# A change to a kernel

A Trainium2 kernel in raw Bass. Each change is traced through the code before it is run; then its result is given, and at the end why.

## The inputs

From the reference program:

~~~python
D_MODEL = 1024
BATCH = 1
SEQ = 128
DEPTH = 2
DEC_BATCH = 1
DEC_SEQ = 256
PAST_LEN = 128
GRID_W = 64
EPS = 1e-6
NEG_BIG = -1e30
ATTN_QBLK = 128
A_HEADS = 4
A_DIM = 32
ROPE_BASE = 10000.0
B_HEADS = 4
B_DK = 64
B_DV = 64
B_CHUNK = 32
C_HEADS = 4
C_DIM = 64
NA_WIN_H = 8
NA_WIN_W = 16
NA_QW = 16
NA_KW = NA_QW + NA_WIN_W
D_GROUPS = 4
D_GROUP_DIM = 64
A_W = A_HEADS * 2 * A_DIM
B_KW = B_HEADS * B_DK
B_VW = B_HEADS * B_DV
C_W = C_HEADS * C_DIM
D_W = D_GROUPS * D_GROUP_DIM
MIX_W = A_W + B_VW + C_W + D_W
PROJ_SPLITS = (A_W, A_W, A_W, B_KW, B_KW, B_KW, B_VW, B_VW, C_W, C_W, C_W, D_W)
PROJ_W = 3 * A_W + 3 * B_KW + 2 * B_VW + 3 * C_W + D_W
N_EXPERTS = 16
N_GROUPS = 4
TOP_K = 2
D_EXPERT = 512
kernel_name = "hybrid_dit_prefix_step"
_drawn_inputs = setup_inputs
def setup_inputs(seed: int = 0) -> dict:
    key = jax.random.key(seed)
    ks = jax.random.split(key, 26)
    f32 = jnp.float32
    nrm = lambda k, shape, s: jax.random.normal(k, shape, f32) * s
    return {
        "x_prompt": nrm(ks[0], (BATCH, SEQ, D_MODEL), 1.0),
        "x_sample": nrm(ks[1], (DEC_BATCH, DEC_SEQ, D_MODEL), 1.0),
        "cache_diff_k": nrm(ks[2], (DEC_BATCH, DEPTH, A_HEADS, PAST_LEN, 2 * A_DIM), 1.0),
        "cache_diff_v": nrm(ks[3], (DEC_BATCH, DEPTH, A_HEADS, PAST_LEN, 2 * A_DIM), 1.0),
        "cache_na_k": nrm(ks[4], (DEC_BATCH, DEPTH, C_HEADS, PAST_LEN, C_DIM), 1.0),
        "cache_na_v": nrm(ks[5], (DEC_BATCH, DEPTH, C_HEADS, PAST_LEN, C_DIM), 1.0),
        "state_hgrn": nrm(ks[6], (DEC_BATCH, DEPTH, 2, B_HEADS, B_DK, B_DV), 0.5),
        "c": nrm(ks[7], (DEC_BATCH, D_MODEL), 1.0),
        "c_ctx": nrm(ks[8], (D_MODEL,), 1.0),
        "norm1_g": 1.0 + nrm(ks[9], (DEPTH, D_MODEL), 0.05),
        "norm2_g": 1.0 + nrm(ks[10], (DEPTH, D_MODEL), 0.05),
        "ada_w": nrm(ks[11], (DEPTH, D_MODEL, 6 * D_MODEL), 0.5 * D_MODEL ** -0.5),
        "ada_b": nrm(ks[12], (DEPTH, 6 * D_MODEL), 0.02),
        "w_in": nrm(ks[13], (DEPTH, D_MODEL, PROJ_W), D_MODEL ** -0.5),
        "w_out": nrm(ks[14], (DEPTH, MIX_W, D_MODEL), MIX_W ** -0.5),
        "diff_lambda": nrm(ks[15], (DEPTH, 4, A_DIM), 0.1),
        "diff_subln_g": 1.0 + nrm(ks[16], (DEPTH, 2 * A_DIM), 0.05),
        "hgrn_lb_logits": nrm(ks[17], (DEPTH, 2, B_KW), 0.5),
        "hgrn_norm_g": 1.0 + nrm(ks[18], (DEPTH, B_DV), 0.05),
        "na_rpb": nrm(ks[19], (DEPTH, C_HEADS, 2 * NA_WIN_H - 1, 2 * NA_WIN_W - 1), 0.5),
        "router_w": nrm(ks[20], (D_MODEL, N_EXPERTS), D_MODEL ** -0.5),
        "router_b": nrm(ks[21], (N_EXPERTS,), 0.01),
        "moe_w_gate": nrm(ks[22], (DEPTH, N_EXPERTS, D_MODEL, D_EXPERT), D_MODEL ** -0.5),
        "moe_w_up": nrm(ks[23], (DEPTH, N_EXPERTS, D_MODEL, D_EXPERT), D_MODEL ** -0.5),
        "moe_w_down": nrm(ks[24], (DEPTH, N_EXPERTS, D_EXPERT, D_MODEL), D_EXPERT ** -0.5),
        "final_norm_g": 1.0 + nrm(ks[25], (D_MODEL,), 0.05),
    }
def setup_inputs(seed=0):
    import zlib
    import numpy as np
    out = dict(_drawn_inputs(seed))
    spreads = {}
    factors = {'state_hgrn': 8.0, 'hgrn_norm_g': 4.049}
    for name, (base, spread) in spreads.items():
        noise = np.random.default_rng([zlib.crc32(name.encode()), seed]).standard_normal(out[name].shape)
        drawn = base * np.exp(spread * noise) if base else spread * noise
        out[name] = __import__('jax').numpy.asarray(drawn.astype(out[name].dtype))
    for name, factor in factors.items():
        out[name] = (out[name] * factor).astype(out[name].dtype)
    return out
~~~

## The kernel

This version passes the check below. Parts that the changes do not touch are left out, as marked.

~~~python
import math
from contextlib import ExitStack
import numpy as np
import concourse.bass as bass
from concourse import mybir
F32 = mybir.dt.float32
U32 = mybir.dt.uint32
ALU = mybir.AluOpType
ACT = mybir.ActivationFunctionType
AX = mybir.AxisListType.X
P = 128
D = 1024
KC = D // P
L = 2
NT = 3
T = NT * P
H = 4
HP = 2
GRID_W = 64
# ... lines 20 to 24 left out
SLOTS = 4
BLK = 4096
LEVELS = [64, 32, 16, 8, 4, 2, 1]
NLEV = len(LEVELS)
# ... lines 29 to 31 left out
RPB_H, RPB_W = 15, 31
RPER = 2 * GRID_W - 1
ADA_FIRST = [0, 1, 2, 3]
# ... lines 35 to 43 left out
PRE = [[("ada", 0, j) for j in ADA_FIRST if l == 0] + [("win", l, j) for j in WIN_ORDER]
       + [("ada", m, j) for m, j in BETWEEN[l]] + [("wout", l, j) for j in range(2)] for l in range(L)]
# ... lines 46 to 49 left out
ATT = ([("A", 0, h) for h in range(H)] + [("C", 0, h) for h in range(H)]
       + [(m, t, h) for m in "AC" for t in (1, 2) for h in range(H)])
# ... lines 52 to 57 left out
def filler_jobs(l, at):
    n = filler(l, at)
# ... lines 60 to 63 left out
def filler(l, at):
    kind, i = at
# ... lines 66 to 69 left out
def pipelined(blocks):
    jobs = []
    for n, (l, j) in enumerate(blocks):
        jobs += [("row", l, j)] + ([("mod", *blocks[n - 1])] if n else [])
    return jobs + [("mod", *blocks[-1])]
def b_jobs(l, n):
    u, h2 = n // 2, n % 2
    jobs = [("kd", l, u)] if h2 == 0 else []
    jobs += [("gram", l, u, h2, g) for g in range(4)] + ([("kv", l, u)] if h2 == 0 else [])
    return jobs + filler_jobs(l, ("B", n))
def layer_jobs(l):
    jobs = pipelined([(0, j) for j in ADA_FIRST]) if l == 0 else []
    jobs += [("hT", 2 * l, k) for k in range(KC)]
    jobs += [("bq", l, 0), ("bq", l, 1)] + [("av", l, t) for t in range(NT)]
    jobs += [("z", l, d, hp) for d in range(2) for hp in range(HP)]
    jobs += [("bvg", l, t) for t in range(NT)] + [("aqk", l, t) for t in range(NT)]
    jobs += b_jobs(l, 0) + b_jobs(l, 1) + [("cq", l, hp) for hp in range(HP)]
    jobs += b_jobs(l, 2) + b_jobs(l, 3) + [("ck", l, hp) for hp in range(HP)] + b_jobs(l, 4) + b_jobs(l, 5)
    jobs += [("cvdu", l, 0), ("cvdu", l, 1)] + b_jobs(l, 6) + b_jobs(l, 7) + [("cvdu", l, 2)]
    jobs += [("du", l, c, w) for c in range(2) for w in range(2)] + [("dy", l, c) for c in range(2)]
    jobs += [("cc", l), ("nk", l)]
    for n in range(NSLOT_PROJ, BSLOTS):
        jobs += b_jobs(l, n)
    jobs += [("bo", l, t, h2) for t in range(NT) for h2 in range(2)]
    jobs += [("aT", l, w, hp) for w in range(2) for hp in range(HP)]
    for i in range(len(ATT) + 3):
        if i < len(ATT):
            jobs += [("sc", l, i, m) for m in range(2 if ATT[i][0] == "A" else 1)]
        if 0 <= i - 2 < len(ATT):
            jobs += [("pT", l, i - 2)]
        if i >= 3:
# ... lines 101 to 107 stand in the diff
    return jobs
def place_jobs():
    place, n, uses = {}, 0, [0] * BANKS
    for l in range(L):
# ... lines 112 to 120 left out
def hybrid_step(nc, x_prompt, x_sample, cache_diff_k, cache_diff_v, cache_na_k, cache_na_v, state_hgrn, ada_w, ada_b,
                w_in, w_out, diff_lambda, diff_subln_g, hgrn_norm_g, router_w, router_b, moe_w_gate, moe_w_up,
                moe_w_down, final_norm_g, params, rpb_pad, consts, masks, slots0, outs):
    y_prompt, y_sample, new_diff_k, new_diff_v, new_na_k, new_na_v, new_state = outs
    place = place_jobs()
    with ExitStack() as ctx:
        def sb(name, shape, dt=F32):
            return ctx.enter_context(nc.sbuf_tensor(name, shape, dt))
        def sem(name):
            return ctx.enter_context(nc.semaphore(name))
        ring = sb("ring", [P, SLOTS, BLK])
        x = sb("x", [P, NT, D])
        hT = sb("hT", [P, KC, T])
        gate = sb("gate", [P, 2, D])
        big = sb("big", [P, 7168])
# ... lines 136 to 141 left out
        bias = sb("bias", [P, H, 2, 4, GRID_W])
        cachek = sb("cachek", [P, 4, H, 64])
# ... lines 144 to 150 left out
        gsub = sb("gsub", [P, 2, L, 64])
# ... lines 152 to 161 left out
        def carve(buf, at, *shape):
            names = "abcde"[:len(shape)]
            v = buf[:, at:at + int(np.prod(shape))]
            if len(shape) == 1:
                return v
            return v.rearrange(f"p ({' '.join(names)}) -> p {' '.join(names)}", **dict(zip(names, shape)))
        def strided(v, offset, *dims):
            return bass.AP(v.tensor, v.offset + offset, [list(v.ap[0])] + [list(d) for d in dims])
        tok = carve(big, 0, NT, PTOK)
        cqT = carve(big, NT * PTOK, HP, T)
        ckT = carve(big, NT * PTOK + HP * T, HP, 4 * P)
        xn = carve(big, 0, NT, D)
        htok = carve(big, 0, NT, D)
        ybuf = carve(big, NT * D, 2, D)
        sS = carve(big, NT * D + 2 * D, FE)
        zb = carve(big, NT * D + 2 * D + FE, FE)
        yr = carve(big, 0, NT, 2, D)
        junk = carve(big, NT * D, D)
        qT = carve(bbuf, 0, HP, T)
        kT = carve(bbuf, HP * T, 2, HP, T)
        C2 = carve(bbuf, 3 * HP * T, HP, NT, 258)
        aqT = carve(bbuf, 0, HP, T)
        akT = carve(bbuf, HP * T, HP, 4 * P)
        oA = carve(bbuf, HP * T + HP * 4 * P, NT * H, 64)
        oC = carve(bbuf, HP * T + HP * 4 * P + NT * H * 64, NT * H, 64)
# ... lines 187 to 194 left out
        oB = carve(dbuf, 10 * T, NT * H, 64)
        squares = carve(mprod[:, :, :].rearrange("p a b -> p (a b)"), 0, NT * H, 64)
        xg = carve(dbuf, 0, 2, D)
        hTg = carve(dbuf, 2 * D, KC, P)
        zTg = carve(dbuf, 2 * D + KC * P, FC, P)
        mflat = mprod[:, :, :].rearrange("p a b -> p (a b)")
        diag = carve(mflat, 0, 2, 4, P)
        rows = gate[:, 0, :].rearrange("p (b n) -> p b n", b=2)
        lamt = carve(mflat, 0, L, 4, 32)
        Ud = carve(hT[:, :, :].rearrange("p a b -> p (a b)"), 0, 2, 768)
        nkout = carve(rtmp, 0, H, 64)
# ... lines 206 to 216 left out
        namask = cst(GRID_W)
# ... lines 218 to 225 left out
        par_lb = carve(par, 2 * L * KC + 48 * L, L, 4)
# ... lines 227 to 235 left out
        lbt, omlb = tmp(L, 4), tmp(L, 4)
        lam = tmp(L)
# ... lines 238 to 244 left out
        lbe = tmp(L, 4)
        lbm = tmp(4)
        lm2 = tmp(L, 2)
        lme = tmp(L, 2)
# ... lines 249 to 264 left out
        full = [sem(f"bank{b}_filled") for b in range(BANKS)]
        free = [sem(f"bank{b}_read_out") for b in range(BANKS)]
        landed = [sem(f"slot{s}_landed") for s in range(SLOTS)]
        d_x, d_const, d_par, d_row, d_out = (sem(n) for n in ("x_landed", "consts_landed", "params_landed", "rows_landed", "outputs_stored"))
# ... lines 269 to 275 stand in the diff
        sync_passed, pool_passed = sem("sync_passed"), sem("pool_passed")
        ov = [{k: sem(f"ov{l}_{k}") for k in ("weights_landed", "tensor", "vector", "scalar", "list_landed", "gathered", "stored")} for l in range(L)]
        table = nc.dram_tensor("slot_table", (NE * T, 4), U32, kind="Internal").ap()
        hrow = nc.dram_tensor("hidden_rows", (T, D), F32, kind="Internal").ap()
        yrow = nc.dram_tensor("expert_rows", (2 * T, D), F32, kind="Internal").ap()
        skew = nc.dram_tensor("skew_rows", (L * H * RPB_H, GRID_W, RPER), F32, kind="Internal").ap()
        d_cache, d_state, d_bias, d_fin = (sem(n) for n in ("cache_landed", "state_landed", "bias_landed", "final_gain_landed"))
        ch_dve, ch_act, ch_pool = (sem(n) for n in ("vector_step", "scalar_step", "pool_step"))
        s_expc, s_sc, s_lbl, s_lbe = (sem(n) for n in ("exp_c_ready", "silu_c_ready", "init_exponents_ready", "init_exps_ready"))
        s_ss, s_ms, s_ln, s_xn = (sem(n) for n in ("sumsq_ready", "meansq_ready", "rstd_guess_ready", "xnorm_ready"))
        s_mod, s_e, s_f, s_lf = (sem(n) for n in ("modulation_ready", "exp_z_ready", "forget_ready", "log_forget_ready"))
        s_q, s_diff, s_dec, s_X, s_att = (sem(n) for n in ("q_ready", "exponents_ready", "decays_ready", "operands_ready", "b_scores_ready"))
        s_rope, s_bias, s_mx, s_pr, s_w = (sem(n) for n in ("rope_done", "bias_masked", "neg_max_ready", "c_latent_probs_ready", "weights_ready"))
        s_pss, s_pln, s_post = (sem(n) for n in ("sub_meansq_ready", "sub_rstd_guess_ready", "subnorm_ready"))
        s_diag, s_sq, s_rstd = sem("gate_diagonals_ready"), sem("head_squares_ready"), sem("head_rstd_ready")
        s_x, s_rl, s_re, s_gates, s_y = (sem(n) for n in ("residual_done", "logits_ready", "router_exp_ready", "gates_ready", "result_ready"))
# ... lines 292 to 299 left out
        def ready(eng, job, i=0):
            b, nth = bank(job, i)
            eng.wait_ge(full[b], nth)
            return ps[:, b, :]
# ... lines 304 to 306 left out
        def release(eng, ins, job, i=0):
# ... lines 308 to 311 left out
        for l in range(L):
# ... lines 313 to 316 left out
            for j in range(2):
                last_job[("wout", l, j)] = ("wo", l, j, NT - 1)
        EXPERT_LAST = ["a", "u", "dn1"]
        def exponents(eng, step, l, u):
            t, hp = UNITS[u]
            c2, out = C2[:, hp, t, :], dec[u % 2]
            for n, m in enumerate(LEVELS):
# ... lines 324 to 326 left out
                step(eng.tensor_tensor(strided(out, n * 2 * P + m, [P, 2], [M, nb], [1, m]), right, ref, ALU.subtract))
                step(eng.tensor_tensor(strided(out, n * 2 * P, [P, 2], [M, nb], [1, m]), ref, left, ALU.subtract))
            at = NLEV * 2 * P
            step(eng.tensor_copy(out[:, at:at + P], c2[:, 1:129]))
            step(eng.tensor_copy(out[:, at + 3 * P:at + 4 * P], c2[:, 129:257]))
            step(eng.tensor_scalar(out[:, at + P:at + 2 * P], c2[:, 129:257], -1.0, c2[:, 257:258], ALU.mult, ALU.add))
            step(eng.tensor_scalar(out[:, at + 2 * P:at + 3 * P], c2[:, 1:129], -1.0, c2[:, 128:129], ALU.mult, ALU.add))
            eng.tensor_copy(out[:, at + 4 * P:at + 4 * P + 2], strided(c2, 128, [129, 2])).then_inc(s_diff, 1)
            eng.wait_ge(s_diff, l * len(UNITS) + u + 1)
        def gate_of(e):
            at = slice(e, e + 1) if isinstance(e, int) else bass.ds(e, 1)
# ... lines 338 to 347 left out
        def _(sp):
            sp.dma_start(par[:, :], params).then_inc(d_par, 16)
            for l in range(L):
                for i_n, (kind, m, j) in enumerate(PRE[l]):
# ... lines 352 to 357 left out
                    if kind == "ada":
                        src = ada_w[m, :, j * 512:(j + 1) * 512]
                    elif kind == "win":
                        src = w_in[l, :, j * 512:(j + 1) * 512]
                    else:
                        src = w_out[l, :, j * 512:(j + 1) * 512]
                    sp.dma_start(ring[:, n % SLOTS, :].rearrange("p (k n) -> p k n", k=KC),
                                 src.rearrange("(k p) n -> p k n", p=P)).then_inc(landed[n % SLOTS], 16)
# ... lines 366 to 368 left out
                def expert_block(e, i, q, first):
                    slot = (len(PRE[l]) + q) % SLOTS
                    if first and q < SLOTS:
                        ready(sp, last_job[PRE[l][len(PRE[l]) - SLOTS + q]])
                    else:
                        back = q - SLOTS
                        ready(sp, (EXPERT_LAST[back % 3], l), i * EXP_PER_BODY + back // 3)
                        if not first:
                            sp.wait_ge(d_par, 16)
                    src = (gview, uview, dview)[q % 3][e]
                    dst = ring[:, slot, :].rearrange("p (k n) -> p k n", k=(KC, KC, FC)[q % 3])
                    sp.dma_start(dst, src).then_inc(landed[slot], 16)
# ... lines 381 to 386 left out
                ready(sp, ("dn1", l), NE - 1)
                sp.wait_ge(s_ovt, l + 1)
                n_ov = sp.value_load(ovt[0:1, 0:1], min_val=0, max_val=MAXOV)
                with sp.If(n_ov > 0):
                    with sp.Fori(0, n_ov) as r:
                        e = sp.value_load(ovt[0:1, bass.ds(r + 1, 1)], min_val=0, max_val=NE - 1)
# ... lines 393 to 403 left out
        def _(pool):
            n_pool = [0]
            def step(ins):
                n_pool[0] += 1
                ins.then_inc(ch_pool, 1)
                pool.wait_ge(ch_pool, n_pool[0])
            pool.dma_start(const[:, :], consts).then_inc(d_const, 16)
            pool.dma_start(mflat[:, 0:L * 128], diff_lambda.rearrange('l a d -> (l a d)').partition_broadcast(P)).then_inc(d_row, 16)
            pool.dma_start(gsub[:, 0, :, :], diff_subln_g.partition_broadcast(P)).then_inc(d_row, 16)
            pool.dma_start(gsub[:, 1, :, :], hgrn_norm_g.partition_broadcast(P)).then_inc(d_row, 16)
            pool.dma_start(mk[:, :, :], masks.rearrange("p (g n) -> p g n", g=GRAM)).then_inc(d_tabs, 16)
# ... lines 415 to 421 stand in the diff
                for n, src in enumerate((cache_diff_k, cache_diff_v, cache_na_k, cache_na_v)):
                    pool.dma_start(cachek[:, n, :, :], src[0, l].rearrange("h p d -> p h d")).then_inc(d_cache, 16)
                for hp in range(HP):
# ... lines 425 to 441 stand in the diff
                    pool.wait_ge(d_st, 16 * HP * 2 * l)
                    pool.wait_ge(d_out, 16 * 4 * l)
                qk = tok[:, 1:3, 0:512]
                for t in range(2):
# ... lines 446 to 448 left out
                    sn = ropes[:, t, :].unsqueeze(1).broadcast_to([P, 16, 16])
                    step(pool.tensor_tensor(rr[:, :, :, 0], pr[:, :, :, 1], sn, ALU.mult))
                    step(pool.tensor_tensor(rr[:, :, :, 1], pr[:, :, :, 0], sn, ALU.mult))
                    step(pool.tensor_tensor(v, v, ropec[:, t, :].unsqueeze(1).broadcast_to([P, 16, 32]), ALU.mult))
                    step(pool.tensor_tensor(pr[:, :, :, 0], pr[:, :, :, 0], rr[:, :, :, 0], ALU.subtract))
                    step(pool.tensor_tensor(pr[:, :, :, 1], pr[:, :, :, 1], rr[:, :, :, 1], ALU.add))
                pool.engine_nop().then_inc(s_rope, 1)
                def later_exponents(u):
                    ready(pool, ("gram", l, u - 2, 1, 3))
# ... lines 458 to 463 stand in the diff
                                   tok[:, 0, c0:c0 + 256].rearrange("p (h d) -> p h d", h=H)).then_inc(d_out, 16)
                moved(pool, ("nk", l))
                pool.dma_start(new_na_k[0, l].rearrange("h p d -> p h d"), nkout).then_inc(d_out, 16)
                moved(pool, ("kv", l, 0))
# ... lines 468 to 472 left out
                for n, o_ in enumerate((oB, oA)):
# ... lines 474 to 483 left out
                    step(pool.tensor_tensor(o_, o_, rs[:, r0:r0 + 12].unsqueeze(2).broadcast_to([P, 12, 64]), ALU.mult))
                    ins = pool.tensor_tensor(o_, o_, gsub[:, 1 - n, l, :].unsqueeze(1).broadcast_to([P, 12, 64]), ALU.mult)
# ... lines 486 to 490 left out
                pool.dma_start(table.rearrange("(p r) w -> p (r w)", p=P), slots0[:, 0:4 * NE * NT]).then_inc(d_tab, 16)
                pool.wait_ge(d_tab, 16 * (l + 1))
                pool.wait_ge(s_pay, l + 1)
                for t in range(NT):
                    for k in range(2):
                        pool.indirect_dma_start(table, bass.IndirectOffsetOnAxis(slotu[:, t, k:k + 1], 0), pay[:, t, k, :],
                                                None).then_inc(d_slot, 16)
                pool.wait_ge(d_slot, 16 * 2 * NT * (l + 1))
                pool.dma_start(lst[:, :, :], table.rearrange("(e s) w -> s e w", e=NE)[0:CAP]).then_inc(d_lst, 16)
                pool.wait_ge(d_lst, 16 * (l + 1))
                pool.wait_ge(d_hrow, 16 * (l + 1))
                def gather(e):
                    pool.indirect_dma_start(xg[:, e % 2, :], None, hrow, bass.IndirectOffsetOnAxis(lst[:, e, 0:1], 0)).then_inc(d_g[e % 2], 16)
                gather(0)
                gather(1)
                for e in range(NE + 1):
                    if e + 2 < NE:
                        ready(pool, ("xt1", l), e)
                        gather(e + 2)
                    if e:
                        moved(pool, ("dn0", l), e - 1)
                        moved(pool, ("dn1", l), e - 1)
                        pool.indirect_dma_start(yrow, bass.IndirectOffsetOnAxis(lst[:, e - 1, 1:2], 0), ybuf[:, (e - 1) % 2, :], None,
# ... lines 514 to 517 left out
                with pool.If(n_ov > 0):
                    for b in range(2):
                        pool.wait_ge(d_sc[b], 16 * (NE // 2) * (l + 1))
                    with pool.Fori(0, n_ov) as r:
                        row = pool.value_load(ovt[0:1, bass.ds(r + (1 + MAXOV), 1)], min_val=0, max_val=(NE - 1) * T + 2 * CAP)
                        pool.dma_start(lsto[:, :], table[bass.ds(row, CAP)]).then_inc(o_["list_landed"], 16)
                        pool.wait_ge(o_["list_landed"], 16 * r + 16)
                        pool.sem_inc(pool_passed, 1)
                        pool.indirect_dma_start(xg[:, 0, :], None, hrow, bass.IndirectOffsetOnAxis(lsto[:, 0:1], 0)).then_inc(o_["gathered"], 16)
                        pool.wait_ge(o_["vector"], 4 * r + 4)
                        pool.sem_inc(pool_passed, 1)
                        pool.indirect_dma_start(yrow, bass.IndirectOffsetOnAxis(lsto[:, 1:2], 0), ybuf[:, 0, :], None,
                                                bounds_check=2 * T - 1, oob_is_err=False).then_inc(o_["stored"], 16)
                        pool.wait_ge(o_["stored"], 16 * r + 16)
                        pool.sem_inc(pool_passed, 1)
# ... lines 533 to 540 stand in the diff
        def _(act):
            n_act = [0]
            def step(ins):
                n_act[0] += 1
                ins.then_inc(ch_act, 1)
                act.wait_ge(ch_act, n_act[0])
            def rstd_guess(a, b, s_in, n_in, s_done):
                act.wait_ge(s_in, n_in)
# ... lines 549 to 559 stand in the diff
                    else:
                        ins.then_inc(s_ss, 1)
                rstd_guess(0, NT, s_ms, n + 1, s_ln)
            def gate_copy(l, which):
                for s in range(2):
                    for b in range(2):
                        p = ready(act, ("gbc", l, which, s, b))
                        release(act, act.activation(gate[:, s, b * 512:(b + 1) * 512], p, ACT.Copy), ("gbc", l, which, s, b))
            def row_copy(blocks, n):
                if n >= 2:
                    ready(act, ("mod", *blocks[n - 2]))
                copy_out(rows[:, n % 2, :], ("row", *blocks[n]), 512)
            def modulate(l, which):
                act.wait_ge(s_mod, 2 * l + which + 1)
                for k in range(1, KC, 2):
                    job = ("hT", 2 * l + which, k)
                    p = ready(act, job)
                    for s, (a, b) in enumerate(((0, P), (P, T))):
                        ins = act.activation(hT[:, k, a:b], p[:, a:b], ACT.Identity, scale=A1[:, which, k, s:s + 1],
                                             bias=modv[:, l, 3 * KC * which + k, s:s + 1])
# ... lines 580 to 582 left out
            def copy_out(dst, job, cols=None, src=None):
                p = ready(act, job)
                release(act, act.activation(dst, p[:, 0:cols] if src is None else src(p), ACT.Copy), job)
            act.dma_start(x[:, 0, :], x_prompt[0]).then_inc(d_x, 16)
# ... lines 587 to 602 stand in the diff
                for t in range(NT):
                    copy_out(tok[:, t, AV:AV + 256], ("av", l, t), 256)
                for d in range(2):
                    for hp in range(HP):
                        moved(act, ("z", l, d, hp))
                act.activation(E, Z, ACT.Exp, scale=-1.0).then_inc(s_e, 1)
                for t in range(NT):
                    p = ready(act, ("bvg", l, t))
# ... lines 611 to 614 left out
                def decays(u):
                    act.wait_ge(s_diff, l * len(UNITS) + u + 1)
                    act.activation(dec[u % 2], dec[u % 2], ACT.Exp).then_inc(s_dec, 1)
                def fill_in(at):
                    n = filler(l, at)
# ... lines 620 to 636 left out
                for hp in range(HP):
                    p = ready(act, ("ck", l, hp))
# ... lines 639 to 652 left out
                copy_out(ckT[:, :, P:2 * P], ("cc", l), src=lambda p: p[:, 0:256].rearrange("p (a b) -> p a b", a=HP))
# ... lines 654 to 660 left out
                for t in range(NT):
                    for h2 in range(2):
                        copy_out(oB[:, t * H + h2:(t + 1) * H:2, :], ("bo", l, t, h2),
                                 src=lambda p: p[:, 0:P].rearrange("p (a b) -> p a b", a=HP))
# ... lines 665 to 668 left out
                for i in range(len(ATT) + 3):
                    if i < len(ATT):
# ... lines 671 to 678 left out
                        else:
                            scale = 32 ** -0.5 if m == "A" else 64 ** -0.5
                            for mp in range(2 if m == "A" else 1):
                                p = ready(act, ("sc", l, i, mp))
                                release(act, act.activation(prob[:, i % 2, mp, 0:nk], p[:, 0:nk], ACT.Exp, scale=scale,
                                                            bias=nmx[:, i % 2, mp:mp + 1],
# ... lines 685 to 711 left out
                act.dma_start(hrow.rearrange("(t p) d -> p t d", p=P), htok).then_inc(d_hrow, 16)
                act.wait_ge(s_rl, l + 1)
                act.activation(score, logit, ACT.Exp, scale=-1.0).then_inc(s_re, 1)
                act.wait_ge(d_lst, 16 * (l + 1))
# ... lines 716 to 746 left out
        def _(dve):
            n_dve = [0]
            def step(ins):
                n_dve[0] += 1
                ins.then_inc(ch_dve, 1)
                dve.wait_ge(ch_dve, n_dve[0])
# ... lines 753 to 758 left out
            def normalize(n):
                dve.wait_ge(s_ss, n + 1)
                dve.tensor_scalar(ms[:, 0:NT], ss[:, 0:NT], 1.0 / D, EPS, ALU.mult, ALU.add).then_inc(s_ms, 1)
# ... lines 762 to 783 left out
            def scales(l, which):
# ... lines 785 to 788 left out
                dve.tensor_tensor(a, a, g[:, l, :].unsqueeze(2).broadcast_to([P, KC, 2]), ALU.mult).then_inc(s_mod, 1)
# ... lines 790 to 800 left out
            def operands(l, u):
# ... lines 802 to 810 left out
                at = NLEV * 2 * P
                if t:
                    step(dve.tensor_tensor(qdec[:, t - 1, hp, :, :], strided(d_, at, [P, 2], [1, P]),
                                           q0.unsqueeze(1).broadcast_to([P, 2, P]), ALU.mult))
                kk = strided(d_, at + 2 * P, [P, 2], [1, P])
                step(dve.tensor_tensor(kk, kk, strided(k0, 0, [HP * T, 2], [1, P]), ALU.mult))
                step(dve.tensor_copy(gdec[:, u, :], d_[:, at + 4 * P:at + 4 * P + 2]))
                dve.tensor_tensor(d_[:, at:at + P], k0, kT[:, 1, hp, t * P:(t + 1) * P], ALU.add).then_inc(s_X, 1)
                dve.wait_ge(s_X, l * len(UNITS) + u + 1)
            def masked_scores(l, u, h2):
                dst = attT[:, 2 * u + h2, :]
                for half in range(2):
                    for g in (2 * half, 2 * half + 1):
                        n = min(4, GRAM - 4 * g)
                        p = ready(dve, ("gram", l, u, h2, g))
# ... lines 826 to 830 left out
                    if half == 0:
                        step(dve.tensor_reduce(dst, red, AX, ALU.add))
                    else:
                        step(dve.tensor_reduce(mprod[:, 7, :], red, AX, ALU.add))
                dve.tensor_tensor(dst, dst, mprod[:, 7, :], ALU.add).then_inc(s_att, 1)
                dve.wait_ge(s_att, (l * len(UNITS) + u) * 2 + h2 + 1)
            def states(l, u):
                t, hp = UNITS[u]
                job = ("kv", l, u)
                p = ready(dve, job)
# ... lines 841 to 854 left out
                release(dve, ins, job)
            step(dve.memset(scp[:, :, :], 0.0))
            dve.wait_ge(s_expc, 1)
            step(dve.tensor_scalar(e1, e1, 1.0, None, ALU.add))
# ... lines 859 to 882 stand in the diff
                    for j in ADA_FIRST:
# ... lines 884 to 889 stand in the diff
                        release(dve, dve.tensor_scalar(Z[:, d, hp, :], p[:, 0:T], -80.0, None, ALU.max), ("z", l, d, hp))
                dve.wait_ge(s_e, l + 1)
                step(dve.tensor_scalar(Z, E, 1.0, None, ALU.add))
                step(dve.reciprocal(Z, Z))
                for d in range(2):
                    for hp in range(HP):
                        w = 2 * d + hp
                        step(dve.tensor_scalar(F[:, d, hp, :], Z[:, d, hp, :], omlb[:, l, w:w + 1], lbt[:, l, w:w + 1], ALU.mult, ALU.add))
                        step(dve.scalar_tensor_tensor(out=kT[:, d, hp, :], in0=E[:, d, hp, :], scalar=omlb[:, l, w:w + 1],
# ... lines 899 to 907 left out
                def fill_in(at):
                    n = filler(l, at)
# ... lines 910 to 925 left out
                for i in range(len(ATT) + 3):
                    if i < len(ATT):
                        m, t, h = ATT[i]
                        nk = T if t else P
                        if m == "C" and t:
# ... lines 931 to 933 left out
                            p = ready(dve, job)
                            step(dve.tensor_scalar(scb[:, i % 2, 0:P], p[:, 0:P], 64 ** -0.5, None, ALU.mult))
                            dve.wait_ge(s_bias, l + 1)
                            release(dve, dve.scalar_tensor_tensor(
                                out=scb[:, i % 2, P:T], in0=p[:, P:T], scalar=64 ** -0.5,
                                in1=bias[:, h, t - 1, :, :].rearrange("p a b -> p (a b)"), op0=ALU.mult, op1=ALU.add), job)
                            step(dve.tensor_reduce(mx[:, i % 2, 0:1], scb[:, i % 2, :], AX, ALU.max))
                            dve.tensor_scalar(nmx[:, i % 2, 0:1], mx[:, i % 2, 0:1], -1.0, None, ALU.mult).then_inc(s_mx, 1)
                        else:
                            nm = 2 if m == "A" else 1
                            scale = 32 ** -0.5 if m == "A" else 64 ** -0.5
                            for mp in range(nm):
                                p = ready(dve, ("sc", l, i, mp))
                                step(dve.tensor_reduce(mx[:, i % 2, mp:mp + 1], p[:, 0:nk], AX, ALU.max))
                            dve.tensor_scalar(nmx[:, i % 2, 0:nm], mx[:, i % 2, 0:nm], -scale, None, ALU.mult).then_inc(s_mx, 1)
                    if 1 <= i <= len(ATT):
# ... lines 950 to 957 left out
                        if m == "A":
                            step(dve.reciprocal(rsum[:, j % 4, :], sums[:, j % 2, :]))
                            step(dve.tensor_scalar(rneg[:, j % 2, :], sums[:, j % 2, 0:1], rsum[:, j % 4, 1:2], lam[:, l:l + 1], ALU.mult, ALU.mult))
                            if j >= 2:
                                ready(dve, ("pT", l, j - 2))
                            dve.scalar_tensor_tensor(out=wmix[:, j % 2, 0:nk], in0=prob[:, j % 2, 1, 0:nk], scalar=rneg[:, j % 2, :],
                                                     in1=prob[:, j % 2, 0, 0:nk], op0=ALU.mult, op1=ALU.add).then_inc(s_w, 1)
                        else:
                            dve.reciprocal(rsum[:, j % 4, 0:1], sums[:, j % 2, 0:1]).then_inc(s_w, 1)
                        dve.wait_ge(s_w, l * len(ATT) + j + 1)
                    fill_in(("AC", i))
                    for n, (at_, c0) in enumerate(((NORM_B, 12), (NORM_A, 0))):
                        if i == at_:
                            dve.wait_ge(s_sq, 2 * l + n + 1)
                            step(dve.tensor_reduce(ss[:, c0:c0 + 12], squares, AX, ALU.add))
# ... lines 973 to 978 left out
                for c in range(0, 6, 2):
                    p = ready(dve, ("mT", l, c))
                    release(dve, dve.tensor_copy(hT[:, c, :], p[:, 0:T]), ("mT", l, c))
                gate_diagonals(l, 0)
# ... lines 983 to 999 stand in the diff
                normalize(2 * l + 1)
                modulate(l, 1)
                for t in range(NT):
                    p = ready(dve, ("hb", l, t, 0))
                    release(dve, dve.tensor_copy(htok[:, t, 0:512], p), ("hb", l, t, 0))
                p = ready(dve, ("rt", l))
# ... lines 1006 to 1009 left out
                step(dve.reciprocal(score, score))
                step(dve.tensor_tensor(selv, score, rbias[:, :].unsqueeze(1).broadcast_to([P, NT, NE]), ALU.add))
                sg = selv.rearrange("p t (g e) -> p (t g) e", e=4)
                rankb = rank.unsqueeze(1).broadcast_to([P, NT * 4, 4])
                def first_max(one_hot, values, best, n):
                    rb = rank.unsqueeze(1).broadcast_to([P, n, 4])
                    step(dve.tensor_reduce(best, values, AX, ALU.max))
                    step(dve.tensor_tensor(eqv[:, 0:n, :], values, best.unsqueeze(2).broadcast_to([P, n, 4]), ALU.is_equal))
                    step(dve.tensor_tensor(eqv[:, 0:n, :], eqv[:, 0:n, :], rb, ALU.mult))
                    step(dve.tensor_reduce(gsel[:, 0:n], eqv[:, 0:n, :], AX, ALU.max))
                    step(dve.tensor_tensor(one_hot, eqv[:, 0:n, :], gsel[:, 0:n].unsqueeze(2).broadcast_to([P, n, 4]), ALU.is_equal))
# ... lines 1021 to 1026 left out
                for oh in (oh1, oh2):
                    v = oh.rearrange("p (t g) e -> p t g e", g=4)
                    step(dve.tensor_tensor(v, v, g4.unsqueeze(3).broadcast_to([P, NT, 4, 4]), ALU.mult))
# ... lines 1030 to 1033 left out
                step(dve.tensor_reduce(den, gates, AX, ALU.add))
                step(dve.reciprocal(den, den))
                step(dve.tensor_tensor(gates, gates, den.unsqueeze(2).broadcast_to([P, NT, NE]), ALU.mult))
                p = ready(dve, ("pos", l))
                step(dve.tensor_tensor(posn, p[:, 0:NT * NE].rearrange("p (t e) -> p t e", t=NT),
                                       erow.unsqueeze(1).broadcast_to([P, NT, NE]), ALU.add))
# ... lines 1040 to 1042 left out
                for k in range(2):
                    step(dve.tensor_tensor(tmp3, picks[k], posn, ALU.mult))
                    step(dve.tensor_reduce(slotf[:, :, k:k + 1], tmp3, AX, ALU.add))
                    step(dve.tensor_tensor(tmp3, picks[k], gates, ALU.mult))
                    step(dve.tensor_reduce(payf[:, :, k, 2:3], tmp3, AX, ALU.add))
# ... lines 1048 to 1052 left out
                step(dve.tensor_tensor(pexc, pin, novv, ALU.subtract))
                rb = ridx.unsqueeze(2).broadcast_to([P, MAXOV, NE])
                def over_experts(v):
                    return v.unsqueeze(1).broadcast_to([P, MAXOV, NE])
# ... lines 1057 to 1060 left out
                step(dve.tensor_reduce(oeid, mat2, AX, ALU.add))
                step(dve.tensor_tensor(mat2, rb, over_experts(pexc), ALU.subtract))
# ... lines 1063 to 1065 left out
                step(dve.tensor_reduce(orow, mat2, AX, ALU.add))
# ... lines 1067 to 1071 left out
                dve.wait_ge(d_lst, 16 * (l + 1))
                def expert(i, es, first=False, last=False):
                    e = i * EXP_PER_BODY + es
                    if not last:
                        p = ready(dve, ("xt0", l), e)
                        release(dve, dve.tensor_copy(hTg[:, 0:4, :].rearrange("p a b -> p (a b)"), p), ("xt0", l), e)
                    if not first:
                        p = ready(dve, ("dn1", l), e - 1)
                        stored(dve, l, i, es - 1)
                        release(dve, dve.tensor_scalar(ybuf[:, (es - 1) % 2, 512:1024], p, gate_of(e - 1), None, ALU.mult), ("dn1", l), e - 1)
                    if not last:
                        p = ready(dve, ("u", l), e)
# ... lines 1084 to 1103 left out
                        dve.wait_ge(o_["tensor"], 4 * r + 3)
                        sub(dve.tensor_copy(zTg.rearrange("p a b -> p (a b)"), ps[:, 4, :]), 3)
                        dve.wait_ge(o_["tensor"], 4 * r + 4)
                        sub(dve.tensor_scalar(ybuf[:, 0, :], ps[:, 5:7, :].rearrange("p a b -> p (a b)"), lsto[:, 2:3].bitcast(F32), None, ALU.mult), 4)
# ... lines 1108 to 1119 stand in the diff
        @block.tensor
        def _(pe):
            def slot(l, kind, j):
                n = BLOCK_NO[(kind, l, j)]
                pe.wait_ge(landed[n % SLOTS], 16 * (n // SLOTS + 1))
                return ring[:, n % SLOTS, :].rearrange("p (k n) -> p k n", k=KC)
# ... lines 1126 to 1131 left out
            def mod_rows(l, j):
                w, job = slot(l, "ada", j), ("row", l, j)
# ... lines 1134 to 1162 left out
            def by_token(l, w, job, t, c0, c1):
                p = begin(pe, job)
                fill(matmuls(p[:, 0:c1 - c0], [(hT[:, k, t * P:(t + 1) * P], w[:, k, c0:c1]) for k in range(KC)]), job)
# ... lines 1166 to 1169 left out
            for l in range(L):
                if l == 0:
                    for n, j in enumerate(ADA_FIRST):
                        mod_rows(0, j)
                        if n == 0:
                            pe.wait_ge(d_const, 16)
# ... lines 1176 to 1185 left out
                def b_products(n):
                    u, h2 = n // 2, n % 2
                    t, hp = UNITS[u]
                    d_, at = dec[u % 2], NLEV * 2 * P
# ... lines 1190 to 1298 left out
                for i in range(len(ATT) + 3):
# ... lines 1300 to 1315 left out
                    if 0 <= i - 2 < len(ATT):
                        m, t, h = ATT[i - 2]
                        pe.wait_ge(s_w, l * len(ATT) + i - 1)
                        src = wmix[:, i % 2, :] if m == "A" else prob[:, i % 2, 0, :]
                        transposes(("pT", l, i - 2), [src[:, n * P:(n + 1) * P] for n in range(3 if t else 1)])
# ... lines 1321 to 1335 left out
                for c in range(6):
                    src = (oA, oB, oC)[c // 2].rearrange("p (t h) c -> p t (h c)", t=NT)
                    transposes(("mT", l, c), [src[:, t, (c % 2) * P:(c % 2 + 1) * P] for t in range(NT)])
                for c in range(6):
                    moved(pe, ("mT", l, c))
# ... lines 1341 to 1350 stand in the diff
                    for b in range(2):
                        transposes(("hb", l, t, b), [hT[:, k, t * P:(t + 1) * P] for k in range(4 * b, 4 * b + 4)])
                job = ("rt", l)
                p = begin(pe, job)
                pe.wait_ge(d_row, 16 * 5)
# ... lines 1356 to 1504 left out
~~~

## The check

Each version is built for the chip and then run in the instruction-level simulator with its race detector on. The run must end, and the outputs must be finite and agree with the reference within bounds. A version can fail by a data race, a semaphore race, a deadlock, NaN or inf, wrong values, a read of memory that it has not written, or a refusal by the build. The simulator fills memory that was never written with NaN and refuses most reads of bytes that still belong to an earlier tile.

## Change 1, to the kernel above

~~~diff
--- before.py
+++ after.py
@@ -101,7 +101,7 @@
             jobs += [("ao", l, i - 3)]
         jobs += filler_jobs(l, ("AC", i))
     jobs += [("mT", l, c) for c in range(6)] + [("gbc", l, 0, s, b) for s in range(2) for b in range(2)]
-    jobs += [("wo", l, b, t) for b in range(2) for t in range(NT)]
+    jobs += [("wo", l, b, t) for t in range(NT) for b in range(2)]
     jobs += [("gbc", l, 1, s, b) for s in range(2) for b in range(2)]
     jobs += [("hT", 2 * l + 1, k) for k in range(KC)] + [("hb", l, t, b) for t in range(NT) for b in range(2)]
     jobs += [("rt", l), ("pos", l)]
@@ -269,7 +269,8 @@
         d_st, d_y = sem("scan_states_stored"), sem("y_stored")
         d_tabs = sem("masks_and_records_landed")
         d_skew = sem("skew_rows_written")
-        d_tab, d_hrow, d_slot, d_lst, d_yr = (sem(n) for n in ("table_cleared", "hidden_rows_stored", "slots_scattered", "slot_lists_landed", "expert_rows_landed"))
+        d_tab, d_hrow, d_slot, d_lst = (sem(n) for n in ("table_cleared", "hidden_rows_stored", "slots_scattered", "slot_lists_landed"))
+        d_yr = [sem(f"expert_rows_landed{t}") for t in range(NT)]
         d_g = [sem(f"gathered{i}") for i in range(2)]
         d_sc = [sem(f"expert_rows_stored{i}") for i in range(2)]
         s_sel, s_pay, s_ovt = (sem(n) for n in ("choices_ready", "slots_ready", "overflow_table_ready"))
@@ -415,7 +416,6 @@
             pool.dma_start(pay[:, :, :, :], slots0[:, 4 * NE * NT:].rearrange("p (t k w) -> p t k w", t=NT, k=2)).then_inc(d_tabs, 16)
             pool.dma_start(wrt[:, :, :], router_w.rearrange("(k p) n -> p k n", p=P)).then_inc(d_row, 16)
             pool.dma_start(rbias[:, :], router_b.partition_broadcast(P)).then_inc(d_row, 16)
-            pool.dma_start(skew, rpb_pad.unsqueeze(1).broadcast_to([L * H * RPB_H, GRID_W, RPER])).then_inc(d_skew, 16)
             for l in range(L):
                 if l:
                     moved(pool, ("ao", l - 1, len(ATT) - 1))
@@ -425,17 +425,8 @@
                     for d in range(2):
                         pool.dma_start(S0[:, hp, d, :], state_hgrn[0, l, d, 2 * hp:2 * hp + 2].rearrange("h k v -> (h k) v")).then_inc(d_state, 16)
                 if l == 0:
-                    pool.wait_ge(d_skew, 16)
-                for h in range(H):
-                    for qt in range(2):
-                        for r2 in range(2):
-                            at = ((l * H + h) * RPB_H + 7 - 2 * qt - r2) * GRID_W * RPER + GRID_W - 1
-                            src = bass.AP(skew.tensor, skew.offset + at, [[RPER - 1, GRID_W], [GRID_W * RPER, 4], [1, GRID_W]])
-                            pool.dma_start(bias[64 * r2:64 * r2 + 64, h, qt, :, :], src).then_inc(d_bias, 16)
-                pool.wait_ge(d_const, 16)
-                pool.wait_ge(d_bias, 256 * (l + 1))
-                bv3 = bias[:, :, :, :, :].rearrange("p h q r c -> p (h q r) c")
-                pool.tensor_tensor(bv3, bv3, namask.unsqueeze(1).broadcast_to([P, 32, GRID_W]), ALU.add).then_inc(s_bias, 1)
+                    ready(pool, ("z", 0, 1, 1))
+                    pool.dma_start(skew, rpb_pad.unsqueeze(1).broadcast_to([L * H * RPB_H, GRID_W, RPER])).then_inc(d_skew, 16)
                 for t in range(NT):
                     moved(pool, ("aqk", l, t))
                 if l:
@@ -458,6 +449,18 @@
                     exponents(pool, step, l, u)
                 for u in range(2, len(UNITS)):
                     later_exponents(u)
+                if l == 0:
+                    pool.wait_ge(d_skew, 16)
+                for h in range(H):
+                    for qt in range(2):
+                        for r2 in range(2):
+                            at = ((l * H + h) * RPB_H + 7 - 2 * qt - r2) * GRID_W * RPER + GRID_W - 1
+                            src = bass.AP(skew.tensor, skew.offset + at, [[RPER - 1, GRID_W], [GRID_W * RPER, 4], [1, GRID_W]])
+                            pool.dma_start(bias[64 * r2:64 * r2 + 64, h, qt, :, :], src).then_inc(d_bias, 16)
+                pool.wait_ge(d_const, 16)
+                pool.wait_ge(d_bias, 256 * (l + 1))
+                bv3 = bias[:, :, :, :, :].rearrange("p h q r c -> p (h q r) c")
+                pool.tensor_tensor(bv3, bv3, namask.unsqueeze(1).broadcast_to([P, 32, GRID_W]), ALU.add).then_inc(s_bias, 1)
                 moved(pool, ("cvdu", l, 0))
                 for dst, c0 in ((new_diff_k, AK), (new_diff_v, AV), (new_na_v, CV)):
                     pool.dma_start(dst[0, l].rearrange("h p d -> p h d"),
@@ -533,8 +536,8 @@
                 for b in range(2):
                     pool.wait_ge(d_sc[b], 16 * (NE // 2) * (l + 1))
                 for t in range(NT):
-                    pool.dma_start(yr[:, t, :, :], yrow[2 * t * P:2 * (t + 1) * P].rearrange("(p k) d -> p k d", k=2)).then_inc(d_yr, 16)
-            pool.wait_ge(s_x, 2 * L)
+                    pool.dma_start(yr[:, t, :, :], yrow[2 * t * P:2 * (t + 1) * P].rearrange("(p k) d -> p k d", k=2)).then_inc(d_yr[t], 16)
+            pool.wait_ge(s_x, NT * 2 * L)
             pool.dma_start(gate[:, 0, :], final_norm_g.partition_broadcast(P)).then_inc(d_fin, 16)
             pool.wait_ge(d_st, 16 * HP * 2 * L)
         @block.scalar
@@ -549,11 +552,11 @@
                 step(act.activation(lnv[:, a:b], ms[:, a:b], ACT.Ln))
                 act.activation(rs[:, a:b], lnv[:, a:b], ACT.Exp, scale=-0.5).then_inc(s_done, 1)
             def sum_squares(n):
-                if n:
-                    act.wait_ge(s_x, n)
-                else:
-                    act.wait_ge(d_x, 32)
-                for t in range(NT):
+                for t in range(NT):
+                    if n:
+                        act.wait_ge(s_x, NT * (n - 1) + t + 1)
+                    elif t == 0:
+                        act.wait_ge(d_x, 32)
                     ins = act.activation(junk, x[:, t, :], ACT.Square, accum_out=ss[:, t:t + 1])
                     if t < NT - 1:
                         step(ins)
@@ -587,16 +590,16 @@
             act.dma_start(x[:, 1:3, :], x_sample[0].rearrange("(t p) d -> p t d", p=P)).then_inc(d_x, 16)
             act.wait_ge(d_par, 16)
             act.activation(e1, par_c, ACT.Exp, scale=-1.0).then_inc(s_expc, 1)
-            act.wait_ge(s_lbl, 1)
-            act.activation(lbe, lbe, ACT.Exp).then_inc(s_lbe, 1)
-            act.activation(lme, lm2, ACT.Exp).then_inc(s_lbe, 1)
-            c_lat = 0
             for l in range(L):
                 sum_squares(2 * l)
                 if l == 0:
                     for n in range(len(ADA_FIRST)):
                         row_copy([(0, j) for j in ADA_FIRST], n)
                 modulate(l, 0)
+                if l == 0:
+                    act.wait_ge(s_lbl, 1)
+                    act.activation(lbe, lbe, ACT.Exp).then_inc(s_lbe, 1)
+                    act.activation(lme, lm2, ACT.Exp).then_inc(s_lbe, 1)
                 for hp in range(HP):
                     p = ready(act, ("bq", l, hp))
                     release(act, act.activation(qT[:, hp, :], p[:, 0:T], ACT.Silu), ("bq", l, hp))
@@ -859,24 +862,7 @@
             step(dve.reciprocal(e1, e1))
             dve.wait_ge(d_par, 16)
             dve.tensor_tensor(scp[:, :, 0:2], par_c, e1, ALU.mult).then_inc(s_sc, 1)
-            dve.wait_ge(d_row, 16 * 5)
             dve.wait_ge(d_const, 16)
-            step(dve.tensor_tensor(lbm, par_lb[:, 0, :], par_lb[:, 1, :], ALU.max))
-            step(dve.tensor_tensor(lbe, par_lb, lbm.unsqueeze(1).broadcast_to([P, L, 4]), ALU.subtract))
-            step(dve.tensor_tensor(lamt[:, :, 0::2, :], lamt[:, :, 0::2, :], lamt[:, :, 1::2, :], ALU.mult))
-            dve.tensor_reduce(lm2, lamt[:, :, 0::2, :], AX, ALU.add).then_inc(s_lbl, 1)
-            dve.wait_ge(s_lbe, 2)
-            step(dve.tensor_tensor(lbm, lbe[:, 0, :], lbe[:, 1, :], ALU.add))
-            step(dve.reciprocal(lbm, lbm))
-            step(dve.tensor_tensor(lbe, lbe, lbm.unsqueeze(1).broadcast_to([P, L, 4]), ALU.mult))
-            step(dve.tensor_tensor(lbt[:, 0, :], lbe[:, 0, :], lbe[:, 0, :], ALU.subtract))
-            step(dve.tensor_tensor(lbt[:, 1, :], lbt[:, 0, :], lbe[:, 1, :], ALU.add))
-            step(dve.tensor_scalar(omlb, lbt, -1.0, 1.0, ALU.mult, ALU.add))
-            for l in range(L):
-                lam_init = 0.8 - 0.6 * math.exp(-0.3 * l)
-                step(dve.tensor_tensor(lam[:, l:l + 1], lme[:, l, 1:2], lme[:, l, 0:1], ALU.subtract))
-                step(dve.tensor_scalar(lam[:, l:l + 1], lam[:, l:l + 1], -lam_init, None, ALU.add))
-                step(dve.tensor_scalar(gsub[:, 0, l, :], gsub[:, 0, l, :], 1.0 - lam_init, None, ALU.mult))
             for l in range(L):
                 normalize(2 * l)
                 if l == 0:
@@ -884,6 +870,24 @@
                         modulation(0, j)
                 scales(l, 0)
                 modulate(l, 0)
+                if l == 0:
+                    dve.wait_ge(d_row, 16 * 5)
+                    step(dve.tensor_tensor(lbm, par_lb[:, 0, :], par_lb[:, 1, :], ALU.max))
+                    step(dve.tensor_tensor(lbe, par_lb, lbm.unsqueeze(1).broadcast_to([P, L, 4]), ALU.subtract))
+                    step(dve.tensor_tensor(lamt[:, :, 0::2, :], lamt[:, :, 0::2, :], lamt[:, :, 1::2, :], ALU.mult))
+                    dve.tensor_reduce(lm2, lamt[:, :, 0::2, :], AX, ALU.add).then_inc(s_lbl, 1)
+                    dve.wait_ge(s_lbe, 2)
+                    step(dve.tensor_tensor(lbm, lbe[:, 0, :], lbe[:, 1, :], ALU.add))
+                    step(dve.reciprocal(lbm, lbm))
+                    step(dve.tensor_tensor(lbe, lbe, lbm.unsqueeze(1).broadcast_to([P, L, 4]), ALU.mult))
+                    step(dve.tensor_tensor(lbt[:, 0, :], lbe[:, 0, :], lbe[:, 0, :], ALU.subtract))
+                    step(dve.tensor_tensor(lbt[:, 1, :], lbt[:, 0, :], lbe[:, 1, :], ALU.add))
+                    step(dve.tensor_scalar(omlb, lbt, -1.0, 1.0, ALU.mult, ALU.add))
+                    for m in range(L):
+                        lam_init = 0.8 - 0.6 * math.exp(-0.3 * m)
+                        step(dve.tensor_tensor(lam[:, m:m + 1], lme[:, m, 1:2], lme[:, m, 0:1], ALU.subtract))
+                        step(dve.tensor_scalar(lam[:, m:m + 1], lam[:, m:m + 1], -lam_init, None, ALU.add))
+                        step(dve.tensor_scalar(gsub[:, 0, m, :], gsub[:, 0, m, :], 1.0 - lam_init, None, ALU.mult))
                 for d in range(2):
                     for hp in range(HP):
                         p = ready(dve, ("z", l, d, hp))
@@ -983,17 +987,17 @@
                 for s in range(2):
                     for b in range(2):
                         moved(dve, ("gbc", l, 0, s, b))
-                for b in range(2):
-                    for t in range(NT):
+                for t in range(NT):
+                    for b in range(2):
                         job = ("wo", l, b, t)
                         p = ready(dve, job)
                         release(dve, dve.tensor_tensor(mflat[:, 0:512], p, gate[:, min(t, 1), b * 512:(b + 1) * 512], ALU.mult), job)
                         xs = x[:, t, b * 512:(b + 1) * 512]
                         ins = dve.tensor_tensor(xs, xs, mflat[:, 0:512], ALU.add)
-                        if (b, t) != (1, NT - 1):
+                        if b == 0:
                             step(ins)
-                ins.then_inc(s_x, 1)
-                dve.wait_ge(s_x, 2 * l + 1)
+                    ins.then_inc(s_x, 1)
+                    dve.wait_ge(s_x, NT * 2 * l + t + 1)
                 gate_diagonals(l, 1)
                 scales(l, 1)
                 dve.wait_ge(d_out, 16 * 4 * (l + 1))
@@ -1108,12 +1112,13 @@
                 for s in range(2):
                     for b in range(2):
                         moved(dve, ("gbc", l, 1, s, b))
-                dve.wait_ge(d_yr, 16 * NT * (l + 1))
-                step(dve.tensor_tensor(yr[:, :, 0, :], yr[:, :, 0, :], yr[:, :, 1, :], ALU.add))
-                step(dve.tensor_tensor(yr[:, 0, 0, :], yr[:, 0, 0, :], gate[:, 0, :], ALU.mult))
-                step(dve.tensor_tensor(yr[:, 1:3, 0, :], yr[:, 1:3, 0, :], gate[:, 1, :].unsqueeze(1).broadcast_to([P, 2, D]), ALU.mult))
-                dve.tensor_tensor(x[:, :, :], x[:, :, :], yr[:, :, 0, :], ALU.add).then_inc(s_x, 1)
-                dve.wait_ge(s_x, 2 * l + 2)
+                for t in range(NT):
+                    dve.wait_ge(d_yr[t], 16 * (l + 1))
+                    y = yr[:, t, 0, :]
+                    step(dve.tensor_tensor(y, y, yr[:, t, 1, :], ALU.add))
+                    step(dve.tensor_tensor(y, y, gate[:, min(t, 1), :], ALU.mult))
+                    dve.tensor_tensor(x[:, t, :], x[:, t, :], y, ALU.add).then_inc(s_x, 1)
+                    dve.wait_ge(s_x, NT * (2 * l + 1) + t + 1)
             normalize(2 * L)
             dve.wait_ge(d_fin, 16)
             dve.tensor_tensor(xn, xn, gate[:, 0, :].unsqueeze(1).broadcast_to([P, NT, D]), ALU.mult).then_inc(s_y, 1)
@@ -1341,10 +1346,9 @@
                 for c in range(2):
                     moved(pe, ("dy", l, c))
                 gate_spread(l, 0)
-                for b in range(2):
-                    w = slot(l, "wout", b)
-                    for t in range(NT):
-                        by_token(l, w, ("wo", l, b, t), t, 0, 512)
+                for t in range(NT):
+                    for b in range(2):
+                        by_token(l, slot(l, "wout", b), ("wo", l, b, t), t, 0, 512)
                 gate_spread(l, 1)
                 hidden(2 * l + 1)
                 for t in range(NT):
~~~

### Trace

1. Hunks in order.
- layer_jobs: the wo jobs go from (b, t) order to (t, b).
- Semaphores: d_yr becomes a list of NT = 3.
- Pool: the skew write moves behind `ready(pool, ("z", 0, 1, 1))`.
- Pool: the 16 bias DMAs, the d_const and d_bias waits and the mask add move behind the exponents.
- Pool tail: yr loads increment d_yr[t], and the s_x target becomes NT * 2 * L = 12.
- ACT sum_squares: one s_x wait per t, with junk and ss as outputs.
- ACT: the lbe and lme exponentials move behind modulate(0, 0).
- DVE: the lbt and lam setup moves to the same place.
- DVE wo loop: (t, b), with one s_x increment per t.
- DVE expert sum: done per t on yr[:, t].
- PE wo loop: (t, b).

2. Order of the wo jobs. The job list, the PE loop and the DVE loop all run (t0,b0), (t0,b1), (t1,b0) up to (t2,b1), so bank turns agree. `last_job[("wout", l, j)] = ("wo", l, j, NT - 1)` still names the last use of each block: (0, 2) is fifth and (1, 2) is sixth. PE now waits for landed three times per block. Could a refill of the slot raise that count before the third wait? SP refills only after the block's t = 2 job is filled, which lies behind that wait. This closes.

3. d_yr. Three loads per layer go one to each semaphore, and DVE waits `d_yr[t], 16 * (l + 1)`: 16, then 32. One DMA per semaphore per layer means no mixing of partial counts.

4. Moved skew and bias. The removed pool waits are d_skew, d_const and d_bias, all of which now come later. Do the rope tables ropes and ropec come from consts, read before `pool.wait_ge(d_const, 16)`? Their definition is left out. Even so, pool has waited for the z job of PE, and PE passed `pe.wait_ge(d_const, 16)` at its first mod_rows, so the constants landed before. In layer 1 the `moved(pool, ("ao", l - 1, len(ATT) - 1))` at the loop head still precedes the bias writes. DVE reads bias only after `dve.wait_ge(s_bias, l + 1)`, in the attention loop. Pool's later_exponents need only gram jobs, which come before attention, so the delay forms no printed cycle.

5. Moved setup. DVE runs normalize(0), modulation, scales and modulate, then produces lbe and lm2 and increments s_lbl. ACT runs sum_squares(0), the row copies and its half of modulate, then waits for s_lbl. DVE's wait for s_lbe 2 follows its own increment of s_lbl, so neither blocks the other.
- d_row 80 still covers the five loads: diff_lambda, two gsub halves, wrt and rbias.
- lamt lies in mflat, whose printed writers (gate diagonals, masked scores, wo products) all come later. The body of modulation is left out.
- lbt and omlb are first read in the printed z code after the setup.

6. s_x arithmetic. The wo loop gives 3 per layer and the expert sum another 3.
- For l = 0, wo waits 1, 2, 3 and the expert sum 4, 5, 6.
- For l = 1, these are 7, 8, 9 and 10, 11, 12.
- sum_squares(1) waits 1, 2, 3; sum_squares(2) waits `NT * (n - 1) + t + 1` = 4, 5, 6; the last one, n = 4, waits 10, 11, 12.
- Pool waits 12 before it overwrites gate[:, 0, :].

`ins.then_inc(s_x, 1)` sits in the t loop, after the inner loop, and the b = 0 add is stepped. The counts close.

7. What changes is what each s_x value means. At 1 or 4 ACT may now start while DVE still works on t = 1 and 2. x[:, 0, :] is finished by then, so reading it is sound. What else does ACT touch? `ins = act.activation(junk, x[:, t, :], ACT.Square, ...)` writes junk, and `junk = carve(big, NT * D, D)` is columns 3072 to 4095 of big.

8. First the odd case, n = 1, after wo. The remaining wo work of DVE uses mflat, gate, x and PSUM; PE uses hT and the ring. None of it is in big. tok is in big, and a store of `tok[:, 0, c0:c0 + 256]` may still be reading. PTOK is not printed. From NT * PTOK + 768 + 1024 fitting in 7168, PTOK is at most 1792, so token tile 0 ends at or before column 1792, below 3072. No overlap.

9. Then the even case, n = 2, after the expert sum of layer 0. `yr = carve(big, 0, NT, 2, D)` occupies columns 0 to 6143:
- yr[:, 0] is 0 to 2047.
- yr[:, 1, 0] is 2048 to 3071.
- yr[:, 1, 1] is 3072 to 4095.
- yr[:, 2] is 4096 to 6143.

junk is therefore exactly yr[:, 1, 1, :]. Does anything hold ACT until t = 1 has been consumed?

10. DVE at t = 0: it waits for d_yr[0], adds, multiplies, adds into x[:, 0, :], and s_x becomes 4. It then goes to t = 1: it waits for d_yr[1] and reads in `step(dve.tensor_tensor(y, y, yr[:, t, 1, :], ALU.add))`, which covers columns 3072 to 4095. ACT at layer 1 opens with sum_squares(2), passes `act.wait_ge(s_x, 4)`, and writes columns 3072 to 4095. No edge runs from DVE's t = 1 read to that write; the edge for it is s_x = 5, which ACT awaits only before t = 1. Nor does s_x = 4 imply that d_yr[1] arrived, so the load of yr[:, 1] can also be writing those columns. The Trainium skill's architecture page states that engines run in parallel and synchronise only through semaphores.

11. Could the old form have hidden this? Its single s_x increment came after the whole sum had read yr, so junk was free. Splitting the increment removed that order. An unseen ACT wait in the left-out end of layer 0 would have to depend on DVE's t = 1 add, and the only printed signal from that add is s_x itself, or ch_dve, which DVE alone is shown waiting on. The same clash recurs at n = 4. If ACT's write landed first, tile 1 would also get squares in place of expert rows.

12. Weighing. Job order, counters, the moved setup and the bias move all close in the printed lines. One fault remains: ACT's junk write against DVE's read, and the load, of yr[:, 1, 1, :], unordered on every schedule. It should be met at the end of layer 0, before any output comparison. A data race is forecast.

Verdict before the run: it fails with a data race (chance of passing: 4 in 100).

### Result

The version failed with a data race.

~~~text
RaceCondition: Single-core race (core 0)
WRITE(big) without proper synchronization with prior op WRITE(big) that updates expert_rows_landed1 to 16, but this WRITE only waited on expert_rows_landed1 >= 0. The prior op is SDMA packets on SWDGE queue 0 (qPoolDynamic) engines 0,1,2,3,4,5,6,7,8,9,10,11,12,13,14,15 (#82 on engine 0).
Prior Instruction I-933 :  PL DMACopy out=[dt.float32@big_set+2048:[[7168, 128], [1, 2048]]] in=[dt.float32@expert_rows_set+262144:[[2048, 128], [1, 2048]]] queue=qPoolDynamic mode=Copy oob_is_err=True cce_op=AluOpType.bypass single_packet=False ant_dge_precooked=False  update:S[expert_rows_landed1]+=16
Current Instruction I-2261 : ACT Activation wait:S[residual_done]>=4 out=[dt.float32@big_set+3072:[[7168, 128], [1, 1024]], dt.float32@small_set:[[320, 128], [1, 1]]] in=[dt.float32@x_set:[[3072, 128], [1, 1024]], 0, 1, 0] func=ActivationFunctionType.Square  update:S[scalar_step]++1
~~~

## Trying a fix

Steps 9 and 10 found it. I-2261, with `residual_done` at least 4, writes junk at big columns 3072 to 4095. I-933 loads token tile 1 into columns 2048 to 4095 under `expert_rows_landed1`, which ACT has not awaited. Junk needs columns outside `yr`.

~~~diff
--- before.py
+++ after.py
@@ -177,5 +177,5 @@
         zb = carve(big, NT * D + 2 * D + FE, FE)
         yr = carve(big, 0, NT, 2, D)
-        junk = carve(big, NT * D, D)
+        junk = carve(big, 2 * NT * D, D)
         qT = carve(bbuf, 0, HP, T)
         kT = carve(bbuf, HP * T, 2, HP, T)
~~~

The new junk covers columns 6144 to 7167, exactly the end of `big` and beyond all of `yr`, so both even cases close with the per-tile waits kept. The columns may overlap `ckT` or `zb`; PE's uses of those precede the wo jobs and the expert stores respectively, and later writers follow the `s_ss` handshake. A left-out use of `junk`, or a fault in layer 1 hidden so far, is the remaining risk. Chance of passing: 88 in 100.

The patched version passed the check.

In the simulated run no unordered access met `junk` on columns 6144 to 7167; the patched version was not run on a chip. The patch cures the fault by disjoint bytes and gives up no per-tile wait or other part of the change. The one line also covers n = 4, so no other place needs mending. The forecast's ordering of PE's `ckT` and `zb` uses rests partly on left-out lines.

## Why change 1 failed

The deciding rule is from the Trainium skill: engines order only through semaphores, and only a DMA's full completion increment means that its data has landed. Before the change, `junk` overlapped `yr` too, but DVE awaited all three loads and read all of `yr` before its single `s_x` increment. A chip could be harmed too: squares that land between the load and DVE's read of tile 1 corrupt x (not run).

The trace in hindsight. Steps 9 and 10 decided it: junk is "exactly yr[:, 1, 1, :]", and s_x = 4 does not "imply that d_yr[1] arrived". The message names the load's write, which the trace had as its second party after DVE's read; both clashes have one cause. The recounts of steps 6 and 8 hold: s_x targets 4, 5, 6 and 10, 11, 12, and PTOK at most 1792. Step 4 left the ropes definition unseen, step 5 the body of modulation, and step 11 the end of layer 0 in ACT; the message settles the last, since no such wait protected the write. The pass of the patched version, in the checker only, shows no fault in the moved setup or bias. The clash at n = 4 was never reported, as the failing run stopped at the first one.

To carry over. When one completion increment is split into one per tile, check what else the old increment protected: list every buffer the released consumer reads or writes, scratch outputs included. Compare its reads with what other engines or DMAs may still be writing, and its writes with what they may still be reading or writing.
